# A change to a kernel

A Trainium2 kernel in Tile for eight cores. Each change is traced through the code before it is run; then its result is given, and at the end why.

## The inputs

From the reference program:

~~~python
D_MODEL = 1024
BATCH = 1
SEQ = 256
DEPTH = 1
SSM_EXPAND = 2
D_INNER = SSM_EXPAND * D_MODEL
SSM_HEAD_DIM = 64
SSM_HEADS = D_INNER // SSM_HEAD_DIM
SSM_GROUPS = 4
SSM_STATE = 128
SSM_CONV = 4
SSM_CHUNK = 128
D_CONV = D_INNER + 2 * SSM_GROUPS * SSM_STATE
ATT_HEADS = 16
ATT_HEAD_DIM = 64
ATT_KV_GROUPS = 4
ATT_HPG = ATT_HEADS // ATT_KV_GROUPS
ATT_WIDTH = ATT_HEADS * ATT_HEAD_DIM
KV_WIDTH = ATT_KV_GROUPS * ATT_HEAD_DIM
CMP_BLOCK = 32
CMP_STRIDE = 16
CMP_HIDDEN = 256
SLC_BLOCK = 64
SLC_TOPK = 16
WINDOW = 512
ATT_Q_BLOCK = 64
FORCE_BONUS = 1000.0
N_BRANCH = 2
EPS = 1e-6
NEG_INF = -1e30
IN_SIZES = (D_INNER, D_CONV, SSM_HEADS, ATT_WIDTH, 6 * KV_WIDTH, 3 * ATT_HEADS, ATT_WIDTH, N_BRANCH * D_MODEL)
IN_SPLITS = tuple(int(v) for v in np.cumsum(IN_SIZES)[:-1])
IN_TOTAL = int(sum(IN_SIZES))
kernel_name = 'hybrid_ssd_nsa_griffin_block'
_drawn_inputs = setup_float32
def setup_float32(seed: int = 0) -> dict:
    key = jax.random.key(0)
    ks = jax.random.split(key, 24)
    nl = DEPTH
    def nrm(k, shape, sd):
        return jax.random.normal(k, shape, jnp.float32) * sd
    dt0 = jnp.exp(jax.random.uniform(ks[9], (nl, SSM_HEADS), jnp.float32, math.log(1e-3), math.log(1e-1)))
    fan_cmp = CMP_BLOCK * ATT_HEAD_DIM
    return {
        'x': nrm(ks[0], (BATCH, SEQ, D_MODEL), 1.0),
        'c': nrm(ks[1], (BATCH, D_MODEL), 1.0),
        'w_ada': nrm(ks[2], (nl, D_MODEL, 3 * D_MODEL), 0.5 * D_MODEL ** -0.5),
        'b_ada': nrm(ks[3], (nl, 3 * D_MODEL), 0.01),
        'g_pre': 1.0 + nrm(ks[4], (nl, D_MODEL), 0.05),
        'g_post': 1.0 + nrm(ks[5], (nl, D_MODEL), 0.05),
        'w_in': nrm(ks[6], (nl, D_MODEL, IN_TOTAL), D_MODEL ** -0.5),
        'conv_w': nrm(ks[7], (nl, SSM_CONV, D_CONV), SSM_CONV ** -0.5),
        'conv_b': nrm(ks[8], (nl, D_CONV), 0.01),
        'dt_bias': dt0 + jnp.log(-jnp.expm1(-dt0)),
        'a_log': jnp.log(jax.random.uniform(ks[10], (nl, SSM_HEADS), jnp.float32, 1.0, 16.0)),
        'd_skip': 1.0 + nrm(ks[11], (nl, SSM_HEADS), 0.1),
        'g_ssm_norm': 1.0 + nrm(ks[12], (nl, D_INNER), 0.05),
        'w_ssm_out': nrm(ks[13], (nl, D_INNER, D_MODEL), D_INNER ** -0.5),
        'cmp_pos_k': nrm(ks[14], (nl, CMP_BLOCK, ATT_HEAD_DIM), 0.1),
        'cmp_w1_k': nrm(ks[15], (nl, fan_cmp, CMP_HIDDEN), fan_cmp ** -0.5),
        'cmp_w2_k': nrm(ks[16], (nl, CMP_HIDDEN, ATT_HEAD_DIM), CMP_HIDDEN ** -0.5),
        'cmp_pos_v': nrm(ks[17], (nl, CMP_BLOCK, ATT_HEAD_DIM), 0.1),
        'cmp_w1_v': nrm(ks[18], (nl, fan_cmp, CMP_HIDDEN), fan_cmp ** -0.5),
        'cmp_w2_v': nrm(ks[19], (nl, CMP_HIDDEN, ATT_HEAD_DIM), CMP_HIDDEN ** -0.5),
        'w_nsa_out': nrm(ks[20], (nl, ATT_WIDTH, D_MODEL), ATT_WIDTH ** -0.5),
        'w_out': nrm(ks[21], (nl, D_MODEL, D_MODEL), D_MODEL ** -0.5),
    }
def setup_float32(seed=0):
    import zlib
    import numpy as np
    out = dict(_drawn_inputs(seed))
    spreads = {}
    factors = {'b_ada': 4.38,
     'conv_b': 8.0,
     'd_skip': 2.923,
     'g_ssm_norm': 2.891,
     'cmp_pos_k': 64.0,
     'cmp_pos_v': 6.157,
     'cmp_w1_k': 5.192,
     'cmp_w2_k': 5.071}
    for name, (base, spread) in spreads.items():
        noise = np.random.default_rng([zlib.crc32(name.encode()), seed]).standard_normal(out[name].shape)
        drawn = base * np.exp(spread * noise) if base else spread * noise
        out[name] = jnp.asarray(drawn.astype(out[name].dtype))
    for name, factor in factors.items():
        out[name] = (out[name] * factor).astype(out[name].dtype)
    return out
def setup_inputs():
    return {k: jnp.asarray(v).astype(jnp.bfloat16) for k, v in setup_float32(0).items()}
~~~

## The kernel

This version passes the check below. Parts that the changes do not touch are left out, as marked.

~~~python
from contextlib import ExitStack
import ml_dtypes
import numpy as np
import concourse.bass as bass
from concourse import mybir
BF = mybir.dt.bfloat16
F32 = mybir.dt.float32
ACT = mybir.ActivationFunctionType
ALU = mybir.AluOpType
AX = mybir.AxisListType
ALL = ("core_a", "core_b", "hbm")
GROUPS = [list(range(8))]
EPS = 1e-6
def input_shard_spec():
    return {
        "w_ada": (None, None, ALL),
        "b_ada": (None, ALL),
        "dt_bias": (None, ALL),
        "a_log": (None, ALL),
        "d_skip": (None, ALL),
        "g_ssm_norm": (None, ALL),
        "w_ssm_out": (None, ALL, None),
# ... lines 23 to 27 left out
    }
def _bf(a):
    return np.ascontiguousarray(np.asarray(a, np.float32).astype(ml_dtypes.bfloat16))
def _consts():
    i = np.arange(128)
    k, l = i[:, None], i[None, :]
    ident = (k == l).astype(np.float32)
    tri = (k <= l).astype(np.float32)
    ones = np.ones((128, 128), np.float32)
    ct = np.concatenate(
        [
            tri,
            ones,
            (k > l).astype(np.float32),
            np.where(l > k, -1e30, 0.0),
# ... lines 43 to 64 left out
    kaug[:, :512] = np.tile(np.arange(256), 2)
# ... lines 66 to 72 left out
def kernel(tc, ins, outs):
    nc = tc.nc
    V, S, G, P, SY = nc.vector, nc.scalar, nc.gpsimd, nc.tensor, nc.sync
    ident_n, ct_n, qaug_n, kaug_n, bs_n, e_n = _consts()
    ident_d = nc.inline_tensor(ident_n, "c_ident")
    ct_d = nc.inline_tensor(ct_n, "c_ct")
    qaug_d = nc.inline_tensor(qaug_n, "c_qaug")
    kaug_d = nc.inline_tensor(kaug_n, "c_kaug")
    bs_d = nc.inline_tensor(bs_n, "c_bs")
    e_d = nc.inline_tensor(e_n, "c_e")
    ET = mybir.EngineType
    order = {ET.PE, ET.Activation, ET.DVE, ET.SP, ET.Pool}
    with ExitStack() as st:
        sb = st.enter_context(tc.sbuf_pool(name="sb", bufs=1))
        wk = st.enter_context(tc.sbuf_pool(name="wk", bufs=3))
        psp = st.enter_context(tc.psum_pool(name="psp", bufs=2))
        psb = st.enter_context(tc.psum_pool(name="psb", bufs=3))
        psm = st.enter_context(tc.psum_pool(name="psm", bufs=2))
        psa = st.enter_context(tc.psum_pool(name="psa", bufs=1))
        def T(shape, dt, name):
            return sb.tile(shape, dt, name=name)
        def pp():
            return psp.tile([128, 256], F32, name="pp", tag="pp")
        def big(shape, dt):
            return psb.tile(shape, dt, name="big", tag="big")
        def mm(shape, dt):
            return psm.tile(shape, dt, name="mm", tag="mm")
        ada = T([128, 8, 3], F32, "ada")
        kva = T([64, 8, 272], BF, "kva")
        hg = T([128, 8, 60], BF, "hg")
        ssg = T([128, 8, 2], F32, "ssg")
        yr = T([128, 8, 256], BF, "yr")
        m0x = T([128, 8, 32], BF, "m0x")
        og = T([128, 8, 256], BF, "og")
        m1x = T([128, 8, 32], BF, "m1x")
# ... lines 108 to 110 left out
        st.enter_context(tc.manual_schedule(engines=order))
        sem_of = {t.name: cc.sems[i] for i, t in enumerate(shared)}
        def exchange(out, in_, pattern="R p f -> S p R f", kind="repeat", view=None):
            sem = sem_of[out.name]
            dst = out[:] if view is None else view
            inc = cc.remote_dma_broadcast_einops(dst, in_, remote_sem=sem, **{kind: pattern})
            cc.wait_inc(sem, inc, acquire=[dst])
# ... lines 118 to 121 left out
        pid = SY.partition_id()
        pidg = G.partition_id()
        pidv = V.partition_id()
# ... lines 125 to 134 left out
        ident = T([128, 128], BF, "ident")
        vc8 = T([8, 128], BF, "vc8")
        S.dma_start(out=vc8[:], in_=ins["c"][0].rearrange("(k p) -> k p", p=128))
        S.dma_start(out=ident[:], in_=ident_d[:, :])
        bada = T([1, 384], BF, "bada")
        S.dma_start(out=bada[:], in_=ins["b_ada"][:, :])
        vt_in = T([34, 128], BF, "vt_in")
        S.dma_start(out=vt_in[0:8, :], in_=ins["g_pre"][0].rearrange("(k p) -> k p", p=128))
# ... lines 143 to 156 left out
        win = ins["w_in"][0].rearrange("(k p) n -> p k n", p=128)
        kvv = win[:, :, 6176:7712].rearrange("p k (a b g d) -> p k a b g d", a=3, b=2, g=4)
        bcv = win[:, :, 4096:5120].rearrange("p k (a g n) -> p k a g n", a=2, g=4)
        mgv = win[:, :, 8784:10832].rearrange("p k (a r n) -> p k a r n", a=2, r=8)
        sync_dep = mybir.DependencyInfo(mybir.DependencyClass.Sync, mybir.DependencyReason.DATA)
        flight = []
        def load(out, in_, ahead=6):
            d = SY.dma_start(out=out, in_=in_)
            if out.free_size() * out.partition_size() < 60000:
                return
            if len(flight) >= ahead:
                tc.add_manual_dep(d.ins, flight[-ahead].ins.name, sync_dep, reason="bounded queue")
            flight.append(d)
        def load_halves(out, in_, ahead=6):
            n = out.shape[1] // 2
            for q in range(2):
                load(out[:, n * q : n * q + n], in_[:, n * q : n * q + n], ahead)
# ... lines 174 to 176 left out
        w_t = T([128, 8, 10], BF, "w_t")
        load(w_t[:, :, 0:4], win[:, :, bass.ds(pid * 4 + 5120, 4)])
        dtb = T([128, 4], BF, "dtb")
        load(dtb[:], ins["dt_bias"][0:1, :].broadcast_to([128, 4]))
        alog = T([128, 4], BF, "alog")
        load(alog[:], ins["a_log"][0:1, :].broadcast_to([128, 4]))
        cb = T([1, 512], BF, "cb")
        load(cb[:, 0:256], ins["conv_b"][:, bass.ds(pid * 256, 256)])
        load(
            cb[:, 256:512].rearrange("o (a n) -> o a n", a=2),
            ins["conv_b"][:, 2048:3072].rearrange("o (a g n) -> o a g n", a=2, g=4)[:, :, bass.ds(g, 1), :],
        )
        w_bc = [T([128, 8, 128], BF, f"w_bc{a}") for a in range(2)]
        for a in range(2):
            for q in range(2):
                load(w_bc[a][:, 4 * q : 4 * q + 4], bcv[:, 4 * q : 4 * q + 4, a, bass.ds(g, 1), :])
        w_xs = T([128, 8, 256], BF, "w_xs")
        for q in range(2):
            load(w_xs[:, 4 * q : 4 * q + 4], win[:, 4 * q : 4 * q + 4, bass.ds(pid * 256 + 2048, 256)])
        ct = T([128, 930], BF, "ct")
        load(ct[:], ct_d[:, :])
        w_kk = T([128, 8, 2, 64], BF, "w_kk")
        w_vv = T([128, 8, 2, 64], BF, "w_vv")
        w1 = {}
        w2 = {}
        for n in "kv":
            w1[n] = T([128, 2, 256], BF, "w1" + n)
            load(w1[n][:], ins["cmp_w1_" + n][0].rearrange("(i p) h -> p i h", p=128))
            w2[n] = T([128, 2, 64], BF, "w2" + n)
            load(w2[n][:], ins["cmp_w2_" + n][0].rearrange("(a p) d -> p a d", p=128))
        w_q = T([128, 8, 128], BF, "w_q")
        load_halves(w_q, win[:, :, bass.ds(pid * 128 + 5152, 128)])
        qaT = T([66, 2, 256], BF, "qaT")
        kaT = T([66, 528], BF, "kaT")
        load(qaT[64:66], qaug_d[bass.ds(pid, 1), :, :, :])
        load(kaT[64:66, :], kaug_d[:, :])
        for b in range(2):
            load(w_kk[:, :, b, :], kvv[:, :, 1 + b, 0, bass.ds(g, 1), :])
        w_z = T([128, 8, 256], BF, "w_z")
        load_halves(w_z, win[:, :, bass.ds(pid * 256, 256)])
        for b in range(2):
            load(w_vv[:, :, b, :], kvv[:, :, 1 + b, 1, bass.ds(g, 1), :])
        load(w_t[:, :, 4:10], win[:, :, bass.ds(pid * 6 + 7712, 6)])
        w_za = T([128, 8, 128], BF, "w_za")
        load_halves(w_za, win[:, :, bass.ds(pid * 128 + 7760, 128)])
# ... lines 222 to 238 left out
        T0, SL, NEGM, MCB = ct[:, 0:256], ct[:, 256:384], ct[:, 384:512], ct[:, 512:896]
        ones = ct[:, 128:256]
        qa = [qaT[:, h, :] for h in range(2)]
        ka = [kaT[:, 256 * b : 256 * b + 256] for b in range(2)]
        kca = kaT[:, 512:528]
        wps = psa.tile([128, 256], F32, name="acc", tag="acc")
        def warm(n):
            for _ in range(n):
                P.matmul(wps[:], dum[:, 0:128], dum[:], start=True, stop=True)
# ... lines 248 to 290 left out
        diag = T([128, 16, 128], BF, "diag")
        def dg(ti, t):
            return (t * 2 + ti) if ti < 2 else (8 + t * 2 + ti - 2)
        def mkdiag(ti):
            for t in range(4):
                i = dg(ti, t)
                (G if ti < 2 else V).tensor_scalar(diag[:, i, :], ident[:], vt[:, 16 + i : 17 + i], None, ALU.mult)
# ... lines 298 to 317 left out
        for k in range(8):
# ... lines 319 to 321 left out
            else:
                S.activation(hT[:, k, :], src, ACT.Identity, bias=adaf[:, k : k + 1], scale=s1[:, k : k + 1])
        def projT(w, ps=None):
            ps = pp() if ps is None else ps
            for k in range(8):
                P.matmul(ps[:], w(k), hT[:, k, :], start=(k == 0), stop=(k == 7))
            return ps
        def small(lo, hi):
            tps = mm([128, 2, 6], F32)
            for c in range(2):
                for k in range(8):
                    P.matmul(tps[:, c, 0 : hi - lo], hT[:, k, 128 * c : 128 * c + 128], w_t[:, k, lo:hi], start=(k == 0), stop=(k == 7))
            return tps[:, :, 0 : hi - lo]
        def conv_in(w, ti, dve=False):
            ps = projT(w)
            if dve:
                V.tensor_copy(uc[ti][:, 3:259], ps[:])
            else:
                S.activation(uc[ti][:, 3:259], ps[:], ACT.Copy)
        def conv(ti):
            ps2 = mm([128, 256], F32)
            for t in range(4):
                P.matmul(ps2[:], diag[:, dg(ti, t), :], uc[ti][:, t : t + 256], start=(t == 0), stop=False)
            P.matmul(ps2[:], cb[:, 128 * ti : 128 * ti + 128], onerow[:], start=False, stop=True)
            th = wk.tile([128, 256], F32, name="th", tag="th")
            S.activation(th[:], ps2[:], ACT.Tanh, scale=0.5)
            o = T([128, 256], BF, f"cv{ti}")
            V.scalar_tensor_tensor(o[:], th[:], 1.0, ps2[:], ALU.add, ALU.mult)
            return o
        def silu2(ps, name):
            th = wk.tile([128, 256], F32, name="th", tag="th")
            S.activation(th[:], ps[:], ACT.Tanh, scale=0.5)
            zs = T([128, 256], BF, name)
            V.scalar_tensor_tensor(zs[:], th[:], 1.0, ps[:], ALU.add, ALU.mult)
            return zs
        pps = mm([64, 8], BF)
        for ni in range(2):
            P.transpose(pps[:, 4 * ni : 4 * ni + 4], pos_in[:, 64 * ni : 64 * ni + 64], ident[0:4, 0:4])
        posT = T([64, 8], F32, "posT")
# ... lines 361 to 367 left out
        dtr = T([128, 2, 4], F32, "dtr")
        V.tensor_tensor(dtr[:], dps, dtb[:].unsqueeze(1).broadcast_to([128, 2, 4]), ALU.add)
        dt = T([128, 2, 4], F32, "dt")
        S.activation(dt[:], dtr[:], ACT.Softplus)
        aexp = T([128, 4], F32, "aexp")
        S.activation(aexp[:], alog[:], ACT.Exp)
        conv_in(lambda k: w_bc[0][:, k, :], 2, dve=True)
        V.tensor_copy(posT[:], pps[:])
        conv_in(lambda k: w_bc[1][:, k, :], 3, dve=True)
        dth = T([128, 2, 4], F32, "dth")
        V.tensor_scalar(dth[:], dt[:], 0.5, None, ALU.mult)
        adt = T([128, 2, 4], F32, "adt")
        V.scalar_tensor_tensor(adt[:], dt[:], -1.0, aexp[:].unsqueeze(1).broadcast_to([128, 2, 4]), ALU.mult, ALU.mult)
        slm = T([128, 2, 4, 128], BF, "slm")
        tr1 = T([128, 4, 128], BF, "tr1")
        def seg_in(c, hs):
            for h in hs:
                (G if c else V).tensor_scalar(slm[:, c, h, :], SL, adt[:, c, h : h + 1], None, ALU.mult)
                if c == 0:
                    S.activation(tr1[:, h, :], T0[:, 0:128], ACT.Copy, scale=adt[:, 1, h : h + 1])
        dec0 = T([128, 4, 256], BF, "dec0")
        dec1 = T([128, 4, 128], BF, "dec1")
        def seg0(hp):
            sg = big([128, 2, 256], F32)
            for q in range(2):
                h = 2 * hp + q
                P.matmul(sg[:, q, :], slm[:, 0, h, :], T0, start=True, stop=False)
                P.matmul(sg[:, q, 128:256], ones, tr1[:, h, :], start=False, stop=True)
            S.activation(dec0[:, 2 * hp : 2 * hp + 2, :], sg[:], ACT.Exp)
        seg_in(1, range(4))
        dskh = T([128, 2], F32, "dskh")
        G.tensor_scalar(dskh[:], dsk[:], 0.5, None, ALU.mult)
        ddiag = T([128, 2, 128], BF, "ddiag")
        for j in range(2):
            G.tensor_scalar(ddiag[:, j, :], ident[:], dskh[:, j : j + 1], None, ALU.mult)
        conv_in(lambda k: w_xs[:, k, 0:128], 0)
        bT = conv(2)
        seg_in(0, (0, 1))
        conv_in(lambda k: w_xs[:, k, 128:256], 1)
        cT2 = conv(3)
        KK = {n: T([128, 2, 4, 15], BF, "KK" + n) for n in "kv"}
        for ni, n in enumerate("kv"):
            src = kva[:, ni:8:2, bass.ds(pidv * 4, 240)].rearrange("p g (j u) -> p u g j", u=16)
            for q in range(2):
                pos = posT[:, 4 * ni + q : 4 * ni + q + 3 : 2].unsqueeze(2).unsqueeze(3).broadcast_to([64, 2, 4, 15])
                V.tensor_tensor(KK[n][64 * q : 64 * q + 64], src[:, q : q + 3 : 2], pos, ALU.add)
        qps = projT(lambda k: w_q[:, k, :])
        S.activation(qa[0][0:64, :], qps[0:64, :], ACT.Copy, scale=0.125)
        S.activation(qa[1][0:64, :], qps[64:128, :], ACT.Copy, scale=0.125)
        xs0 = conv(0)
        hps = mm([128, 4, 4, 15], F32)
        for ni, n in enumerate("kv"):
            for a in range(2):
                for i in range(2):
                    P.matmul(hps[:, :, 2 * a + ni, :], w1[n][:, i, 128 * a : 128 * a + 128], KK[n][:, i], start=(i == 0), stop=(i == 1))
        hsb = T([128, 4, 2, 60], BF, "hsb")
        S.activation(hsb[:], hps[:].rearrange("p g a j -> p g (a j)").unsqueeze(2).broadcast_to([128, 4, 2, 60]), ACT.Copy)
        exchange(hg, hsb[:].rearrange("p g q f -> p (g q) f"), "R p S f -> S p R f", "rearrange")
        seg_in(0, (2, 3))
        kps = projT(lambda k: w_kk[:, k].rearrange("p a d -> p (a d)"))
        S.activation(ka[0][0:64, :], kps[0:64, :], ACT.Copy)
        S.activation(ka[1][0:64, :], kps[64:128, :], ACT.Copy)
        xs1 = conv(1)
        xsT = [xs0, xs1]
        Pm = T([128, 2, 2, 2, 256], BF, "Pm")
        Pc = T([128, 2, 2, 16], BF, "Pc")
        rs = T([128, 2, 2, 3], F32, "rs")
        nmx = T([128, 2, 2, 2], F32, "nmx")
        nmc = T([128, 2, 2], F32, "nmc")
        cf = T([128, 2, 2, 3], F32, "cf")
        def score(h, c):
            n = 128 * (c + 1)
            sp = big([128, 2, 256], F32)
            for b in range(2):
                P.matmul(sp[:, b, 0:n], qa[h][:, 128 * c : 128 * c + 128], ka[b][:, 0:n], start=True, stop=False)
                P.matmul(sp[:, b, n - 128 : n], ident[:], NEGM, start=False, stop=True)
            V.tensor_reduce(nmx[:, c, h, :], sp[:, :, 0:n], AX.X, ALU.max, negate=True)
            for b in range(2):
                S.activation(Pm[:, c, h, b, 0:n], sp[:, b, 0:n], ACT.Exp, bias=nmx[:, c, h, b : b + 1], accum_out=rs[:, c, h, 1 + b : 2 + b])
        def cf_scale(h):
            V.reciprocal(cf[:, :, h, 1:3], rs[:, :, h, 1:3])
            V.scalar_tensor_tensor(cf[:, :, h, 1:3], gsig[:, :, h, 1:3], 1.0, cf[:, :, h, 1:3], ALU.add, ALU.mult)
            for c in range(2):
                for b in range(2):
                    n = 128 * (c + 1)
                    V.tensor_scalar(Pm[:, c, h, b, 0:n], Pm[:, c, h, b, 0:n], cf[:, c, h, 1 + b : 2 + b], None, ALU.mult)
        M0 = T([128, 4, 256], BF, "M0")
        M1 = T([128, 4, 128], BF, "M1")
        def mask0(j):
            V.tensor_tensor(M0[:, 2 * j : 2 * j + 2], dec0[:, 2 * j : 2 * j + 2], cbm[:, 0:256].unsqueeze(1).broadcast_to([128, 2, 256]), ALU.mult)
        def mask1(eng, j):
            eng.tensor_tensor(M1[:, 2 * j : 2 * j + 2], dec1[:, 2 * j : 2 * j + 2], cbm[:, 256:384].unsqueeze(1).broadcast_to([128, 2, 128]), ALU.mult)
        seg0(0)
        seg0(1)
        sg = big([128, 4, 128], F32)
        for h in range(4):
            P.matmul(sg[:, h, :], slm[:, 1, h, :], T0[:, 0:128], start=True, stop=True)
        S.activation(dec1[:], sg[:], ACT.Exp)
        z0ps = projT(lambda k: w_z[:, k, 0:128])
        cbps = mm([128, 384], F32)
        P.matmul(cbps[:, 0:256], bT[:, 0:128], cT2[:], start=True, stop=True)
        P.matmul(cbps[:, 256:384], bT[:, 128:256], cT2[:, 128:256], start=True, stop=True)
        cbm = T([128, 384], BF, "cbm")
        V.tensor_tensor(cbm[:], cbps[:], MCB, ALU.mult)
        mask1(G, 1)
        zs0 = silu2(z0ps, "zs0")
        xtp = big([128, 2, 256], BF)
        for j in range(2):
            for c in range(2):
                P.transpose(xtp[:, c, 128 * j : 128 * j + 128], xsT[j][:, 128 * c : 128 * c + 128], ident[:])
        mask0(0)
        mask1(V, 0)
        z1ps = projT(lambda k: w_z[:, k, 128:256])
        xdt = T([128, 2, 4, 64], BF, "xdt")
        for c in range(2):
            V.tensor_tensor(
                xdt[:, c], xtp[:, c, :].rearrange("p (h d) -> p h d", h=4),
                dth[:, c, :].unsqueeze(2).broadcast_to([128, 4, 64]), ALU.mult,
            )
        mask0(1)
        hsum = mm([128, 60], F32)
        for r in range(8):
            P.matmul(hsum[:], ident[:], hg[:, r, :], start=(r == 0), stop=(r == 7))
        zs1 = silu2(z1ps, "zs1")
        zsl = [zs0, zs1]
        hth = T([128, 60], F32, "hth")
        S.activation(hth[:], hsum[:], ACT.Tanh, scale=0.5)
        score(0, 0)
        gsh = T([128, 2], F32, "gsh")
        G.tensor_scalar(gsh[:], vt[:, 32:34], 0.5, None, ALU.mult)
        y2 = T([128, 2, 256], BF, "y2")
        yn = T([128, 2, 256], BF, "yn")
        sq = T([128, 2, 256], BF, "sq")
        def ssd(j):
            yp = psa.tile([128, 256], F32, name="acc", tag="acc")
            for q in range(2):
                h = 2 * j + q
                o = yp[64 * q : 64 * q + 64, :]
                P.matmul(o, ddiag[:, j, 64 * q : 64 * q + 64], xsT[j][:], start=True, stop=False)
                P.matmul(o, xdt[:, 0, h, :], M0[:, h, :], start=False, stop=False)
                P.matmul(o[:, 128:256], xdt[:, 1, h, :], M1[:, h, :], start=False, stop=True)
            V.tensor_tensor(y2[:, j, :], yp[:], zsl[j][:], ALU.mult)
            S.activation(sq[:, j, :], y2[:, j, :], ACT.Square)
        ssd(0)
        hid = T([128, 2, 2, 15], BF, "hid")
        V.scalar_tensor_tensor(hid[:].rearrange("p a n j -> p (a n j)"), hth[:], 1.0, hsum[:], ALU.add, ALU.mult)
        score(0, 1)
        ssd(1)
        for j in range(2):
            V.tensor_scalar(yn[:, j, :], y2[:, j, :], gsh[:, j : j + 1], None, ALU.mult)
        cvps = mm([64, 80], F32)
        for a in range(2):
            P.matmul(cvps[:, 0:15], w2["k"][:, a, :], hid[:, a, 0, :], start=(a == 0), stop=(a == 1))
        for a in range(2):
            P.matmul(cvps[0:15, 16:80], hid[:, a, 1, :], w2["v"][:, a, :], start=(a == 0), stop=(a == 1))
        V.tensor_scalar(kca[0:64, 0:15], cvps[:, 0:15], 0.5, None, ALU.mult)
        vcs = T([15, 64], BF, "vcs")
        V.tensor_scalar(vcs[:], cvps[0:15, 16:80], 0.5, None, ALU.mult)
        ssp = mm([128, 2], F32)
        for c in range(2):
            for j in range(2):
                P.matmul(ssp[:, c : c + 1], sq[:, j, 128 * c : 128 * c + 128], ones[:, 0:1], start=(j == 0), stop=(j == 1))
        ssr = T([128, 2], F32, "ssr")
        ssr_i = S.activation(ssr[:], ssp[:], ACT.Copy)
        exchange(ssg, ssr[:])
        w_o = T([128, 8, 1024], BF, "w_o")
        w_ov = ins["w_out"][0].rearrange("(k p) n -> p k n", p=128)
        first = len(flight)
        for q in range(8):
            load(w_o[:, q : q + 1], w_ov[:, q : q + 1], 2)
        tc.add_manual_dep(flight[first].ins, ssr_i.ins.name, sync_dep, reason="exchange ahead of the load")
        score(1, 0)
        vtps = projT(lambda k: w_vv[:, k].rearrange("p a d -> p (a d)"))
        vT = T([128, 256], BF, "vT")
        S.activation(vT[:], vtps[:], ACT.Copy)
        gps = small(4, 10)
        gsig = T([128, 2, 2, 3], F32, "gsig")
        S.activation(gsig[:].rearrange("p c h b -> p c (h b)"), gps, ACT.Tanh, scale=0.5)
        score(1, 1)
        cf_scale(0)
        scp = mm([128, 2, 2, 16], F32)
        for c in range(2):
            for h in range(2):
                P.matmul(scp[:, c, h, 0:15], qa[h][:, 128 * c : 128 * c + 128], kca[:, 0:15], start=True, stop=False)
                P.matmul(scp[:, c, h, 0:15], ident[:], ct[:, 896 + 16 * c : 896 + 16 * c + 15], start=False, stop=True)
        V.tensor_reduce(nmc[:], scp[:, :, :, 0:15], AX.X, ALU.max, negate=True)
        for c in range(2):
            for h in range(2):
                S.activation(Pc[:, c, h, 0:15], scp[:, c, h, 0:15], ACT.Exp, bias=nmc[:, c, h : h + 1], accum_out=rs[:, c, h, 0:1])
        ys = T([128, 8, 2, 128], BF, "ys")
        def ypart(c, mh):
            ps = big([128, 4, 128], F32)
            for j in range(2):
                P.matmul(ps[:].rearrange("p s m -> p (s m)"), yn[:, j, 128 * c : 128 * c + 128], w_so[:, j, 512 * mh : 512 * mh + 512], start=(j == 0), stop=(j == 1))
            dst = ys[:, 4 * mh : 4 * mh + 4, c, :]
            if mh == 0:
                S.activation(dst, ps[:], ACT.Copy)
            else:
                V.tensor_copy(dst, ps[:])
        ypart(0, 0)
        ypart(0, 1)
        ypart(1, 0)
        ypart(1, 1)
        exchange(yr, ys[:].rearrange("p s c m -> p s (c m)"), "R p S f -> S p R f", "rearrange")
        cf_scale(1)
        vps2 = mm([128, 2, 128], BF)
        for c in range(2):
            P.transpose(vps2[:, c, :], vT[:, 128 * c : 128 * c + 128], ident[:])
        vv = T([128, 2, 128], BF, "vv")
        S.activation(vv[:], vps2[:], ACT.Copy)
        V.reciprocal(cf[:, :, :, 0], rs[:, :, :, 0])
        V.scalar_tensor_tensor(cf[:, :, :, 0], gsig[:, :, :, 0], 1.0, cf[:, :, :, 0], ALU.add, ALU.mult)
        V.tensor_tensor(cf[:, :, :, 0], cf[:, :, :, 0], ct[:, 928:930].unsqueeze(2).broadcast_to([128, 2, 2]), ALU.mult)
        V.tensor_tensor(Pc[:, :, :, 0:15], Pc[:, :, :, 0:15], cf[:, :, :, 0:1].broadcast_to([128, 2, 2, 15]), ALU.mult)
        pts = []
        def ptrans(h):
            ptp = big([128, 2, 384], BF)
            for b in range(2):
                P.transpose(ptp[:, b, 0:128], Pm[:, 0, h, b, 0:128], ident[:])
                P.transpose(ptp[:, b, 128:256], Pm[:, 1, h, b, 0:128], ident[:])
                P.transpose(ptp[:, b, 256:384], Pm[:, 1, h, b, 128:256], ident[:])
            pt = wk.tile([128, 2, 384], BF, name="pt", tag="pt")
            S.activation(pt[:], ptp[:], ACT.Copy) if h == 0 else V.tensor_copy(pt[:], ptp[:])
            pts.append(pt)
        zaps = projT(lambda k: w_za[:, k, :])
        ptrans(0)
        zas = silu2(zaps, "zas")
        pctp = mm([15, 2, 256], BF)
        for c in range(2):
            for h in range(2):
                P.transpose(pctp[:, h, 128 * c : 128 * c + 128], Pc[:, c, h, 0:15], ident[:])
        pct = T([15, 2, 256], BF, "pct")
        S.activation(pct[:], pctp[:], ACT.Copy)
        ptrans(1)
        op = psa.tile([128, 256], F32, name="acc", tag="acc")
        for h in range(2):
            pt = pts[h]
            o = op[64 * h : 64 * h + 64, :]
            P.matmul(o, vcs[:], pct[:, h, :], start=True, stop=False)
            for b in range(2):
                P.matmul(o, vv[:, 0, 64 * b : 64 * b + 64], pt[:, b, 0:256], start=False, stop=False)
                P.matmul(o[:, 128:256], vv[:, 1, 64 * b : 64 * b + 64], pt[:, b, 256:384], start=False, stop=(b == 1))
        on = T([128, 256], BF, "on")
        V.scalar_tensor_tensor(on[:], op[:], 0.25, zas[:], ALU.mult, ALU.mult)
        exchange(og, on[:])
        mgs = []
        for a in range(2):
            mps = projT(lambda k: w_mg[a][:, k, :])
            t = T([128, 256], F32, f"mgs{a}")
            S.activation(t[:], mps[:], ACT.Tanh, scale=0.5)
            mgs.append(t)
# ... lines 619 to 623 left out
        dgr = T([128, 4, 2, 128], BF, "dgr")
# ... lines 625 to 638 left out
        for hf in range(2):
            P.matmul(ggbp[:, 128 * hf : 128 * hf + 128], et[:, hf, :], ggr[:], start=True, stop=True)
        S.activation(ggb[:], ggbp[:], ACT.Copy)
        yps = big([128, 256], F32)
        for c in range(2):
            for r in range(8):
                P.matmul(yps[:, 128 * c : 128 * c + 128], yr[:, r, 128 * c : 128 * c + 128], dgr[:, r // 2, c, :], start=(r == 0), stop=(r == 7))
        m0 = T([128, 256], BF, "m0")
        V.scalar_tensor_tensor(m0[:], mgs[0][:], 1.0, yps[:], ALU.add, ALU.mult)
        exchange(m0x, m0[:].rearrange("p (s t) -> p s t", s=8), "R p S f -> S p R f", "rearrange")
        nps = pp()
        for k in range(8):
            P.matmul(nps[:], w_no[:, k, :], og[:, k, :], start=(k == 0), stop=(k == 7))
        m1 = T([128, 256], BF, "m1")
        V.scalar_tensor_tensor(m1[:], mgs[1][:], 1.0, nps[:], ALU.add, ALU.mult)
        exchange(m1x, m1[:].rearrange("p (s t) -> p s t", s=8), "R p S f -> S p R f", "rearrange")
        ops = psa.tile([128, 256], F32, name="acc", tag="acc")
        for i, mx in enumerate((m0x, m1x)):
            for k in range(8):
                for j in range(4):
                    P.matmul(ops[32 * j : 32 * j + 32, :], mx[:, k, :], w_o[:, k, 256 * j : 256 * j + 256], start=(i == 0 and k == 0), stop=(i == 1 and k == 7), tile_position=(0, 32 * j))
        sso = T([128, 1], F32, "sso")
        S.activation(junk[:, 0:256], ops[:], ACT.Square, accum_out=sso[:])
# ... lines 662 to 677 left out
~~~

## The check

Each version is built for the chip and then run in the instruction-level simulator with its race detector on. The run must end, and the outputs must be finite and agree with the reference within bounds. A version can fail by a data race, a semaphore race, a deadlock, NaN or inf, wrong values, a read of memory that it has not written, or a refusal by the build. The simulator fills memory that was never written with NaN and refuses most reads of bytes that still belong to an earlier tile. Tile gives a tile its slot at its first write; tiles of one tag take their slots in the order in which the code first writes them, while other ready work may be reordered; a deadlock over slots is found when the kernel is built. The race detector takes semaphore waits and drains, with what follows from them, as order. Queue order serves between TensorE's matmuls and transposes, except in the row-tile case below; on another engine it does not order a compute instruction's write after an earlier compute instruction's read, whatever the distance. It also counts as data races, when nothing orders them, two engines on one PSUM bank and 32-partition quadrant, reads included; two matmuls from different row tiles of one tiling mode into one bank and quadrant; and two Pool instructions in which different Q7 cores both read or both write the same 16 partitions, the cores being counted from each operand's start partition. A wait on an engine's compute instruction covers its earlier compute instructions. Most reads of SBUF or PSUM bytes last written under another tensor's name are refused, padding included.

## Change 1, to the kernel above

~~~diff
--- before.py
+++ after.py
@@ -86,8 +86,8 @@
         sb = st.enter_context(tc.sbuf_pool(name="sb", bufs=1))
         wk = st.enter_context(tc.sbuf_pool(name="wk", bufs=3))
         psp = st.enter_context(tc.psum_pool(name="psp", bufs=2))
-        psb = st.enter_context(tc.psum_pool(name="psb", bufs=3))
-        psm = st.enter_context(tc.psum_pool(name="psm", bufs=2))
+        psb = st.enter_context(tc.psum_pool(name="psb", bufs=4))
+        psm = st.enter_context(tc.psum_pool(name="psm", bufs=3))
         psa = st.enter_context(tc.psum_pool(name="psa", bufs=1))
         def T(shape, dt, name):
             return sb.tile(shape, dt, name=name)
@@ -180,6 +180,17 @@
         load(dtb[:], ins["dt_bias"][0:1, :].broadcast_to([128, 4]))
         alog = T([128, 4], BF, "alog")
         load(alog[:], ins["a_log"][0:1, :].broadcast_to([128, 4]))
+        w_kk = T([128, 8, 2, 64], BF, "w_kk")
+        w_q = T([128, 8, 128], BF, "w_q")
+        load_halves(w_q, win[:, :, bass.ds(pid * 128 + 5152, 128)])
+        qaT = T([66, 2, 256], BF, "qaT")
+        kaT = T([66, 528], BF, "kaT")
+        load(qaT[64:66], qaug_d[bass.ds(pid, 1), :, :, :])
+        load(kaT[64:66, :], kaug_d[:, :])
+        for b in range(2):
+            load(w_kk[:, :, b, :], kvv[:, :, 1 + b, 0, bass.ds(g, 1), :])
+        ct = T([128, 930], BF, "ct")
+        load(ct[:], ct_d[:, :])
         cb = T([1, 512], BF, "cb")
         load(cb[:, 0:256], ins["conv_b"][:, bass.ds(pid * 256, 256)])
         load(
@@ -190,13 +201,6 @@
         for a in range(2):
             for q in range(2):
                 load(w_bc[a][:, 4 * q : 4 * q + 4], bcv[:, 4 * q : 4 * q + 4, a, bass.ds(g, 1), :])
-        w_xs = T([128, 8, 256], BF, "w_xs")
-        for q in range(2):
-            load(w_xs[:, 4 * q : 4 * q + 4], win[:, 4 * q : 4 * q + 4, bass.ds(pid * 256 + 2048, 256)])
-        ct = T([128, 930], BF, "ct")
-        load(ct[:], ct_d[:, :])
-        w_kk = T([128, 8, 2, 64], BF, "w_kk")
-        w_vv = T([128, 8, 2, 64], BF, "w_vv")
         w1 = {}
         w2 = {}
         for n in "kv":
@@ -204,14 +208,10 @@
             load(w1[n][:], ins["cmp_w1_" + n][0].rearrange("(i p) h -> p i h", p=128))
             w2[n] = T([128, 2, 64], BF, "w2" + n)
             load(w2[n][:], ins["cmp_w2_" + n][0].rearrange("(a p) d -> p a d", p=128))
-        w_q = T([128, 8, 128], BF, "w_q")
-        load_halves(w_q, win[:, :, bass.ds(pid * 128 + 5152, 128)])
-        qaT = T([66, 2, 256], BF, "qaT")
-        kaT = T([66, 528], BF, "kaT")
-        load(qaT[64:66], qaug_d[bass.ds(pid, 1), :, :, :])
-        load(kaT[64:66, :], kaug_d[:, :])
-        for b in range(2):
-            load(w_kk[:, :, b, :], kvv[:, :, 1 + b, 0, bass.ds(g, 1), :])
+        w_xs = T([128, 8, 256], BF, "w_xs")
+        for q in range(2):
+            load(w_xs[:, 4 * q : 4 * q + 4], win[:, 4 * q : 4 * q + 4, bass.ds(pid * 256 + 2048, 256)])
+        w_vv = T([128, 8, 2, 64], BF, "w_vv")
         w_z = T([128, 8, 256], BF, "w_z")
         load_halves(w_z, win[:, :, bass.ds(pid * 256, 256)])
         for b in range(2):
@@ -371,9 +371,10 @@
         S.activation(dt[:], dtr[:], ACT.Softplus)
         aexp = T([128, 4], F32, "aexp")
         S.activation(aexp[:], alog[:], ACT.Exp)
-        conv_in(lambda k: w_bc[0][:, k, :], 2, dve=True)
+        qps = projT(lambda k: w_q[:, k, :])
+        V.tensor_scalar(qa[0][0:64, :], qps[0:64, :], 0.125, None, ALU.mult)
+        V.tensor_scalar(qa[1][0:64, :], qps[64:128, :], 0.125, None, ALU.mult)
         V.tensor_copy(posT[:], pps[:])
-        conv_in(lambda k: w_bc[1][:, k, :], 3, dve=True)
         dth = T([128, 2, 4], F32, "dth")
         V.tensor_scalar(dth[:], dt[:], 0.5, None, ALU.mult)
         adt = T([128, 2, 4], F32, "adt")
@@ -394,41 +395,15 @@
                 P.matmul(sg[:, q, :], slm[:, 0, h, :], T0, start=True, stop=False)
                 P.matmul(sg[:, q, 128:256], ones, tr1[:, h, :], start=False, stop=True)
             S.activation(dec0[:, 2 * hp : 2 * hp + 2, :], sg[:], ACT.Exp)
-        seg_in(1, range(4))
         dskh = T([128, 2], F32, "dskh")
         G.tensor_scalar(dskh[:], dsk[:], 0.5, None, ALU.mult)
         ddiag = T([128, 2, 128], BF, "ddiag")
         for j in range(2):
             G.tensor_scalar(ddiag[:, j, :], ident[:], dskh[:, j : j + 1], None, ALU.mult)
-        conv_in(lambda k: w_xs[:, k, 0:128], 0)
-        bT = conv(2)
-        seg_in(0, (0, 1))
-        conv_in(lambda k: w_xs[:, k, 128:256], 1)
-        cT2 = conv(3)
-        KK = {n: T([128, 2, 4, 15], BF, "KK" + n) for n in "kv"}
-        for ni, n in enumerate("kv"):
-            src = kva[:, ni:8:2, bass.ds(pidv * 4, 240)].rearrange("p g (j u) -> p u g j", u=16)
-            for q in range(2):
-                pos = posT[:, 4 * ni + q : 4 * ni + q + 3 : 2].unsqueeze(2).unsqueeze(3).broadcast_to([64, 2, 4, 15])
-                V.tensor_tensor(KK[n][64 * q : 64 * q + 64], src[:, q : q + 3 : 2], pos, ALU.add)
-        qps = projT(lambda k: w_q[:, k, :])
-        S.activation(qa[0][0:64, :], qps[0:64, :], ACT.Copy, scale=0.125)
-        S.activation(qa[1][0:64, :], qps[64:128, :], ACT.Copy, scale=0.125)
-        xs0 = conv(0)
-        hps = mm([128, 4, 4, 15], F32)
-        for ni, n in enumerate("kv"):
-            for a in range(2):
-                for i in range(2):
-                    P.matmul(hps[:, :, 2 * a + ni, :], w1[n][:, i, 128 * a : 128 * a + 128], KK[n][:, i], start=(i == 0), stop=(i == 1))
-        hsb = T([128, 4, 2, 60], BF, "hsb")
-        S.activation(hsb[:], hps[:].rearrange("p g a j -> p g (a j)").unsqueeze(2).broadcast_to([128, 4, 2, 60]), ACT.Copy)
-        exchange(hg, hsb[:].rearrange("p g q f -> p (g q) f"), "R p S f -> S p R f", "rearrange")
-        seg_in(0, (2, 3))
+        seg_in(1, range(4))
         kps = projT(lambda k: w_kk[:, k].rearrange("p a d -> p (a d)"))
         S.activation(ka[0][0:64, :], kps[0:64, :], ACT.Copy)
         S.activation(ka[1][0:64, :], kps[64:128, :], ACT.Copy)
-        xs1 = conv(1)
-        xsT = [xs0, xs1]
         Pm = T([128, 2, 2, 2, 256], BF, "Pm")
         Pc = T([128, 2, 2, 16], BF, "Pc")
         rs = T([128, 2, 2, 3], F32, "rs")
@@ -457,42 +432,88 @@
             V.tensor_tensor(M0[:, 2 * j : 2 * j + 2], dec0[:, 2 * j : 2 * j + 2], cbm[:, 0:256].unsqueeze(1).broadcast_to([128, 2, 256]), ALU.mult)
         def mask1(eng, j):
             eng.tensor_tensor(M1[:, 2 * j : 2 * j + 2], dec1[:, 2 * j : 2 * j + 2], cbm[:, 256:384].unsqueeze(1).broadcast_to([128, 2, 128]), ALU.mult)
+        conv_in(lambda k: w_bc[0][:, k, :], 2, dve=True)
+        score(0, 0)
+        conv_in(lambda k: w_bc[1][:, k, :], 3, dve=True)
+        bT = conv(2)
+        score(0, 1)
+        KK = {n: T([128, 2, 4, 15], BF, "KK" + n) for n in "kv"}
+        for ni, n in enumerate("kv"):
+            src = kva[:, ni:8:2, bass.ds(pidv * 4, 240)].rearrange("p g (j u) -> p u g j", u=16)
+            for q in range(2):
+                pos = posT[:, 4 * ni + q : 4 * ni + q + 3 : 2].unsqueeze(2).unsqueeze(3).broadcast_to([64, 2, 4, 15])
+                V.tensor_tensor(KK[n][64 * q : 64 * q + 64], src[:, q : q + 3 : 2], pos, ALU.add)
+        cT2 = conv(3)
+        hps = mm([128, 4, 4, 15], F32)
+        for ni, n in enumerate("kv"):
+            for a in range(2):
+                for i in range(2):
+                    P.matmul(hps[:, :, 2 * a + ni, :], w1[n][:, i, 128 * a : 128 * a + 128], KK[n][:, i], start=(i == 0), stop=(i == 1))
+        hsb = T([128, 4, 2, 60], BF, "hsb")
+        S.activation(hsb[:], hps[:].rearrange("p g a j -> p g (a j)").unsqueeze(2).broadcast_to([128, 4, 2, 60]), ACT.Copy)
+        exchange(hg, hsb[:].rearrange("p g q f -> p (g q) f"), "R p S f -> S p R f", "rearrange")
+        seg_in(0, (0, 1))
+        conv_in(lambda k: w_xs[:, k, 0:128], 0)
+        score(1, 0)
+        conv_in(lambda k: w_xs[:, k, 128:256], 1)
+        xs0 = conv(0)
+        seg_in(0, (2, 3))
+        score(1, 1)
+        cbps = mm([128, 384], F32)
+        P.matmul(cbps[:, 0:256], bT[:, 0:128], cT2[:], start=True, stop=True)
+        P.matmul(cbps[:, 256:384], bT[:, 128:256], cT2[:, 128:256], start=True, stop=True)
+        cbm = T([128, 384], BF, "cbm")
+        V.tensor_tensor(cbm[:], cbps[:], MCB, ALU.mult)
         seg0(0)
+        xs1 = conv(1)
+        xsT = [xs0, xs1]
         seg0(1)
         sg = big([128, 4, 128], F32)
         for h in range(4):
             P.matmul(sg[:, h, :], slm[:, 1, h, :], T0[:, 0:128], start=True, stop=True)
         S.activation(dec1[:], sg[:], ACT.Exp)
-        z0ps = projT(lambda k: w_z[:, k, 0:128])
-        cbps = mm([128, 384], F32)
-        P.matmul(cbps[:, 0:256], bT[:, 0:128], cT2[:], start=True, stop=True)
-        P.matmul(cbps[:, 256:384], bT[:, 128:256], cT2[:, 128:256], start=True, stop=True)
-        cbm = T([128, 384], BF, "cbm")
-        V.tensor_tensor(cbm[:], cbps[:], MCB, ALU.mult)
+        mask0(0)
         mask1(G, 1)
-        zs0 = silu2(z0ps, "zs0")
+        gps = small(4, 10)
+        gsig = T([128, 2, 2, 3], F32, "gsig")
+        S.activation(gsig[:].rearrange("p c h b -> p c (h b)"), gps, ACT.Tanh, scale=0.5)
+        vtps = projT(lambda k: w_vv[:, k].rearrange("p a d -> p (a d)"))
+        vT = T([128, 256], BF, "vT")
+        S.activation(vT[:], vtps[:], ACT.Copy)
         xtp = big([128, 2, 256], BF)
         for j in range(2):
             for c in range(2):
                 P.transpose(xtp[:, c, 128 * j : 128 * j + 128], xsT[j][:, 128 * c : 128 * c + 128], ident[:])
-        mask0(0)
         mask1(V, 0)
-        z1ps = projT(lambda k: w_z[:, k, 128:256])
+        mask0(1)
         xdt = T([128, 2, 4, 64], BF, "xdt")
         for c in range(2):
             V.tensor_tensor(
                 xdt[:, c], xtp[:, c, :].rearrange("p (h d) -> p h d", h=4),
                 dth[:, c, :].unsqueeze(2).broadcast_to([128, 4, 64]), ALU.mult,
             )
-        mask0(1)
+        z0ps = projT(lambda k: w_z[:, k, 0:128])
+        cf_scale(0)
         hsum = mm([128, 60], F32)
         for r in range(8):
             P.matmul(hsum[:], ident[:], hg[:, r, :], start=(r == 0), stop=(r == 7))
+        hth = T([128, 60], F32, "hth")
+        S.activation(hth[:], hsum[:], ACT.Tanh, scale=0.5)
+        zs0 = silu2(z0ps, "zs0")
+        hid = T([128, 2, 2, 15], BF, "hid")
+        V.scalar_tensor_tensor(hid[:].rearrange("p a n j -> p (a n j)"), hth[:], 1.0, hsum[:], ALU.add, ALU.mult)
+        z1ps = projT(lambda k: w_z[:, k, 128:256])
+        cvps = mm([64, 80], F32)
+        for a in range(2):
+            P.matmul(cvps[:, 0:15], w2["k"][:, a, :], hid[:, a, 0, :], start=(a == 0), stop=(a == 1))
+        for a in range(2):
+            P.matmul(cvps[0:15, 16:80], hid[:, a, 1, :], w2["v"][:, a, :], start=(a == 0), stop=(a == 1))
+        V.tensor_scalar(kca[0:64, 0:15], cvps[:, 0:15], 0.5, None, ALU.mult)
+        vcs = T([15, 64], BF, "vcs")
+        V.tensor_scalar(vcs[:], cvps[0:15, 16:80], 0.5, None, ALU.mult)
+        cf_scale(1)
         zs1 = silu2(z1ps, "zs1")
         zsl = [zs0, zs1]
-        hth = T([128, 60], F32, "hth")
-        S.activation(hth[:], hsum[:], ACT.Tanh, scale=0.5)
-        score(0, 0)
         gsh = T([128, 2], F32, "gsh")
         G.tensor_scalar(gsh[:], vt[:, 32:34], 0.5, None, ALU.mult)
         y2 = T([128, 2, 256], BF, "y2")
@@ -508,21 +529,48 @@
                 P.matmul(o[:, 128:256], xdt[:, 1, h, :], M1[:, h, :], start=False, stop=True)
             V.tensor_tensor(y2[:, j, :], yp[:], zsl[j][:], ALU.mult)
             S.activation(sq[:, j, :], y2[:, j, :], ACT.Square)
+        pts = []
+        def ptrans(h):
+            ptp = big([128, 2, 384], BF)
+            for b in range(2):
+                P.transpose(ptp[:, b, 0:128], Pm[:, 0, h, b, 0:128], ident[:])
+                P.transpose(ptp[:, b, 128:256], Pm[:, 1, h, b, 0:128], ident[:])
+                P.transpose(ptp[:, b, 256:384], Pm[:, 1, h, b, 128:256], ident[:])
+            pt = wk.tile([128, 2, 384], BF, name="pt", tag="pt")
+            S.activation(pt[:], ptp[:], ACT.Copy) if h == 0 else V.tensor_copy(pt[:], ptp[:])
+            pts.append(pt)
         ssd(0)
-        hid = T([128, 2, 2, 15], BF, "hid")
-        V.scalar_tensor_tensor(hid[:].rearrange("p a n j -> p (a n j)"), hth[:], 1.0, hsum[:], ALU.add, ALU.mult)
-        score(0, 1)
+        ptrans(0)
         ssd(1)
         for j in range(2):
             V.tensor_scalar(yn[:, j, :], y2[:, j, :], gsh[:, j : j + 1], None, ALU.mult)
-        cvps = mm([64, 80], F32)
-        for a in range(2):
-            P.matmul(cvps[:, 0:15], w2["k"][:, a, :], hid[:, a, 0, :], start=(a == 0), stop=(a == 1))
-        for a in range(2):
-            P.matmul(cvps[0:15, 16:80], hid[:, a, 1, :], w2["v"][:, a, :], start=(a == 0), stop=(a == 1))
-        V.tensor_scalar(kca[0:64, 0:15], cvps[:, 0:15], 0.5, None, ALU.mult)
-        vcs = T([15, 64], BF, "vcs")
-        V.tensor_scalar(vcs[:], cvps[0:15, 16:80], 0.5, None, ALU.mult)
+        scp = mm([128, 2, 2, 16], F32)
+        for c in range(2):
+            for h in range(2):
+                P.matmul(scp[:, c, h, 0:15], qa[h][:, 128 * c : 128 * c + 128], kca[:, 0:15], start=True, stop=False)
+                P.matmul(scp[:, c, h, 0:15], ident[:], ct[:, 896 + 16 * c : 896 + 16 * c + 15], start=False, stop=True)
+        V.tensor_reduce(nmc[:], scp[:, :, :, 0:15], AX.X, ALU.max, negate=True)
+        for c in range(2):
+            for h in range(2):
+                S.activation(Pc[:, c, h, 0:15], scp[:, c, h, 0:15], ACT.Exp, bias=nmc[:, c, h : h + 1], accum_out=rs[:, c, h, 0:1])
+        vps2 = mm([128, 2, 128], BF)
+        for c in range(2):
+            P.transpose(vps2[:, c, :], vT[:, 128 * c : 128 * c + 128], ident[:])
+        vv = T([128, 2, 128], BF, "vv")
+        S.activation(vv[:], vps2[:], ACT.Copy)
+        V.reciprocal(cf[:, :, :, 0], rs[:, :, :, 0])
+        V.scalar_tensor_tensor(cf[:, :, :, 0], gsig[:, :, :, 0], 1.0, cf[:, :, :, 0], ALU.add, ALU.mult)
+        V.tensor_tensor(cf[:, :, :, 0], cf[:, :, :, 0], ct[:, 928:930].unsqueeze(2).broadcast_to([128, 2, 2]), ALU.mult)
+        V.tensor_tensor(Pc[:, :, :, 0:15], Pc[:, :, :, 0:15], cf[:, :, :, 0:1].broadcast_to([128, 2, 2, 15]), ALU.mult)
+        zaps = projT(lambda k: w_za[:, k, :])
+        ptrans(1)
+        zas = silu2(zaps, "zas")
+        pctp = mm([15, 2, 256], BF)
+        for c in range(2):
+            for h in range(2):
+                P.transpose(pctp[:, h, 128 * c : 128 * c + 128], Pc[:, c, h, 0:15], ident[:])
+        pct = T([15, 2, 256], BF, "pct")
+        S.activation(pct[:], pctp[:], ACT.Copy)
         ssp = mm([128, 2], F32)
         for c in range(2):
             for j in range(2):
@@ -530,30 +578,21 @@
         ssr = T([128, 2], F32, "ssr")
         ssr_i = S.activation(ssr[:], ssp[:], ACT.Copy)
         exchange(ssg, ssr[:])
+        op = psa.tile([128, 256], F32, name="acc", tag="acc")
+        for h in range(2):
+            pt = pts[h]
+            o = op[64 * h : 64 * h + 64, :]
+            P.matmul(o, vcs[:], pct[:, h, :], start=True, stop=False)
+            for b in range(2):
+                P.matmul(o, vv[:, 0, 64 * b : 64 * b + 64], pt[:, b, 0:256], start=False, stop=False)
+                P.matmul(o[:, 128:256], vv[:, 1, 64 * b : 64 * b + 64], pt[:, b, 256:384], start=False, stop=(b == 1))
+        on = T([128, 256], BF, "on")
+        V.scalar_tensor_tensor(on[:], op[:], 0.25, zas[:], ALU.mult, ALU.mult)
+        exchange(og, on[:])
         w_o = T([128, 8, 1024], BF, "w_o")
         w_ov = ins["w_out"][0].rearrange("(k p) n -> p k n", p=128)
-        first = len(flight)
         for q in range(8):
-            load(w_o[:, q : q + 1], w_ov[:, q : q + 1], 2)
-        tc.add_manual_dep(flight[first].ins, ssr_i.ins.name, sync_dep, reason="exchange ahead of the load")
-        score(1, 0)
-        vtps = projT(lambda k: w_vv[:, k].rearrange("p a d -> p (a d)"))
-        vT = T([128, 256], BF, "vT")
-        S.activation(vT[:], vtps[:], ACT.Copy)
-        gps = small(4, 10)
-        gsig = T([128, 2, 2, 3], F32, "gsig")
-        S.activation(gsig[:].rearrange("p c h b -> p c (h b)"), gps, ACT.Tanh, scale=0.5)
-        score(1, 1)
-        cf_scale(0)
-        scp = mm([128, 2, 2, 16], F32)
-        for c in range(2):
-            for h in range(2):
-                P.matmul(scp[:, c, h, 0:15], qa[h][:, 128 * c : 128 * c + 128], kca[:, 0:15], start=True, stop=False)
-                P.matmul(scp[:, c, h, 0:15], ident[:], ct[:, 896 + 16 * c : 896 + 16 * c + 15], start=False, stop=True)
-        V.tensor_reduce(nmc[:], scp[:, :, :, 0:15], AX.X, ALU.max, negate=True)
-        for c in range(2):
-            for h in range(2):
-                S.activation(Pc[:, c, h, 0:15], scp[:, c, h, 0:15], ACT.Exp, bias=nmc[:, c, h : h + 1], accum_out=rs[:, c, h, 0:1])
+            load(w_o[:, q : q + 1], w_ov[:, q : q + 1], 3)
         ys = T([128, 8, 2, 128], BF, "ys")
         def ypart(c, mh):
             ps = big([128, 4, 128], F32)
@@ -569,47 +608,6 @@
         ypart(1, 0)
         ypart(1, 1)
         exchange(yr, ys[:].rearrange("p s c m -> p s (c m)"), "R p S f -> S p R f", "rearrange")
-        cf_scale(1)
-        vps2 = mm([128, 2, 128], BF)
-        for c in range(2):
-            P.transpose(vps2[:, c, :], vT[:, 128 * c : 128 * c + 128], ident[:])
-        vv = T([128, 2, 128], BF, "vv")
-        S.activation(vv[:], vps2[:], ACT.Copy)
-        V.reciprocal(cf[:, :, :, 0], rs[:, :, :, 0])
-        V.scalar_tensor_tensor(cf[:, :, :, 0], gsig[:, :, :, 0], 1.0, cf[:, :, :, 0], ALU.add, ALU.mult)
-        V.tensor_tensor(cf[:, :, :, 0], cf[:, :, :, 0], ct[:, 928:930].unsqueeze(2).broadcast_to([128, 2, 2]), ALU.mult)
-        V.tensor_tensor(Pc[:, :, :, 0:15], Pc[:, :, :, 0:15], cf[:, :, :, 0:1].broadcast_to([128, 2, 2, 15]), ALU.mult)
-        pts = []
-        def ptrans(h):
-            ptp = big([128, 2, 384], BF)
-            for b in range(2):
-                P.transpose(ptp[:, b, 0:128], Pm[:, 0, h, b, 0:128], ident[:])
-                P.transpose(ptp[:, b, 128:256], Pm[:, 1, h, b, 0:128], ident[:])
-                P.transpose(ptp[:, b, 256:384], Pm[:, 1, h, b, 128:256], ident[:])
-            pt = wk.tile([128, 2, 384], BF, name="pt", tag="pt")
-            S.activation(pt[:], ptp[:], ACT.Copy) if h == 0 else V.tensor_copy(pt[:], ptp[:])
-            pts.append(pt)
-        zaps = projT(lambda k: w_za[:, k, :])
-        ptrans(0)
-        zas = silu2(zaps, "zas")
-        pctp = mm([15, 2, 256], BF)
-        for c in range(2):
-            for h in range(2):
-                P.transpose(pctp[:, h, 128 * c : 128 * c + 128], Pc[:, c, h, 0:15], ident[:])
-        pct = T([15, 2, 256], BF, "pct")
-        S.activation(pct[:], pctp[:], ACT.Copy)
-        ptrans(1)
-        op = psa.tile([128, 256], F32, name="acc", tag="acc")
-        for h in range(2):
-            pt = pts[h]
-            o = op[64 * h : 64 * h + 64, :]
-            P.matmul(o, vcs[:], pct[:, h, :], start=True, stop=False)
-            for b in range(2):
-                P.matmul(o, vv[:, 0, 64 * b : 64 * b + 64], pt[:, b, 0:256], start=False, stop=False)
-                P.matmul(o[:, 128:256], vv[:, 1, 64 * b : 64 * b + 64], pt[:, b, 256:384], start=False, stop=(b == 1))
-        on = T([128, 256], BF, "on")
-        V.scalar_tensor_tensor(on[:], op[:], 0.25, zas[:], ALU.mult, ALU.mult)
-        exchange(og, on[:])
         mgs = []
         for a in range(2):
             mps = projT(lambda k: w_mg[a][:, k, :])
@@ -639,21 +637,21 @@
         for hf in range(2):
             P.matmul(ggbp[:, 128 * hf : 128 * hf + 128], et[:, hf, :], ggr[:], start=True, stop=True)
         S.activation(ggb[:], ggbp[:], ACT.Copy)
-        yps = big([128, 256], F32)
-        for c in range(2):
-            for r in range(8):
-                P.matmul(yps[:, 128 * c : 128 * c + 128], yr[:, r, 128 * c : 128 * c + 128], dgr[:, r // 2, c, :], start=(r == 0), stop=(r == 7))
-        m0 = T([128, 256], BF, "m0")
-        V.scalar_tensor_tensor(m0[:], mgs[0][:], 1.0, yps[:], ALU.add, ALU.mult)
-        exchange(m0x, m0[:].rearrange("p (s t) -> p s t", s=8), "R p S f -> S p R f", "rearrange")
         nps = pp()
         for k in range(8):
             P.matmul(nps[:], w_no[:, k, :], og[:, k, :], start=(k == 0), stop=(k == 7))
         m1 = T([128, 256], BF, "m1")
         V.scalar_tensor_tensor(m1[:], mgs[1][:], 1.0, nps[:], ALU.add, ALU.mult)
         exchange(m1x, m1[:].rearrange("p (s t) -> p s t", s=8), "R p S f -> S p R f", "rearrange")
+        yps = big([128, 256], F32)
+        for c in range(2):
+            for r in range(8):
+                P.matmul(yps[:, 128 * c : 128 * c + 128], yr[:, r, 128 * c : 128 * c + 128], dgr[:, r // 2, c, :], start=(r == 0), stop=(r == 7))
+        m0 = T([128, 256], BF, "m0")
+        V.scalar_tensor_tensor(m0[:], mgs[0][:], 1.0, yps[:], ALU.add, ALU.mult)
+        exchange(m0x, m0[:].rearrange("p (s t) -> p s t", s=8), "R p S f -> S p R f", "rearrange")
         ops = psa.tile([128, 256], F32, name="acc", tag="acc")
-        for i, mx in enumerate((m0x, m1x)):
+        for i, mx in enumerate((m1x, m0x)):
             for k in range(8):
                 for j in range(4):
                     P.matmul(ops[32 * j : 32 * j + 32, :], mx[:, k, :], w_o[:, k, 256 * j : 256 * j + 256], start=(i == 0 and k == 0), stop=(i == 1 and k == 7), tile_position=(0, 32 * j))
~~~

### Trace

1. The diff, hunk by hunk.
 - Pools: `psb` goes from `bufs=3` to `bufs=4`, and `psm` from `bufs=2` to `bufs=3`. `psp` (2) and `psa` (1) stay.
 - Loads: `w_kk`, `w_q`, `qaT`, `kaT` and `ct` move up. `w_xs` and `w_vv` move down.
 - Q projection: moves ahead of the convolutions, and its two scalings go from ScalarE to VectorE.
 - Middle: `conv_in`, `conv`, KK, `hps`, the `hg` exchange and the four `score` calls are reordered. `cbps`, `gsig`, `vT`, `hid`, `cvps` and `cf_scale` move up.
 - Attention: `ptrans`, `vv`, `zaps`, `pctp`, `op` and the `og` exchange move ahead of `ypart`, and `scp` moves up.
 - `w_o`: the load window is 3 instead of 2, and the manual dependency on `ssr_i` is removed.
 - End: `nps`/`m1` go ahead of `yps`/`m0`, and the `ops` loop takes `(m1x, m0x)`.

2. Do the pools still fit in PSUM? By the Trainium skill's page "PSUM — Partial Sum Buffer", there are 128 partitions × 16 KiB, that is 8 banks of 2 KiB per partition. Each pool shown has one tag: `pp` in `psp`, `big` in `psb`, `mm` in `psm`, `acc` in `psa`. A PSUM slot for tiles of up to 2 KiB per partition is padded to one bank, and a tag owns `bufs` slots.
 - Before: 2 + 3 + 2 + 1 = 8 banks, 16384 bytes, exactly full.
 - After: 2 + 4 + 3 + 1 = 10 banks, 20480 bytes, which is 4096 over.

3. Could smaller tiles make it fit? The raw sizes per partition are: `pp` 256 × 4 = 1024 bytes; `big` `[128, 2, 256]` F32 = 2048; the largest `mm` printed, `[128, 384]` F32, = 1536; `acc` 1024. Unpadded, the sum is 2048 + 8192 + 4608 + 1024 = 15872 bytes, under 16384. That layout is not available: slots are padded to a bank, so two live tiles never share one. Packed tiles would also straddle bank edges: with 1536-byte `mm` slots one after another, the second would span bytes 1536 to 3072, while the same page limits one matmul output to one bank. The padded count of 10 stands.

4. Could lifetimes rescue it? All four pools are entered on the same `ExitStack` with `st.enter_context`, so they are open together to the end. No pool closes to hand its banks to another. Left-out lines cannot lower `bufs` of the printed pools; any further tag would only add banks. This is a failure at build.

5. The load hunk: does any reader lose its bytes? `ct` is loaded before its slices `T0`, `SL`, `NEGM` are used. `qaT[64:66]` and `kaT[64:66, :]` are still loaded, while rows 0 to 63 come from `qps` and `kps`. `w_vv` is created before its two loads. Every moved name has its writer ahead of its first read.

6. Are the new VectorE scalings legal? `V.tensor_scalar(qa[1][0:64, :], qps[64:128, :], 0.125, None, ALU.mult)` has one PSUM input, an immediate, and a bf16 SBUF output. The Trainium skill's PSUM page allows VectorE at most one PSUM tensor input, and here there is one. The start partitions 64 and 0 differ only between input and output; the hang clause concerns two SBUF inputs. `qps` keeps its bank until both reads are done, since Tile tracks the accesses. Legal.

7. The scores: does `score(0, 0)` see everything? `Pm`, `rs`, `nmx` and `cf` are created above it. `ka[0]` and `ka[1]` are copied from `kps` just before. At c = 0, n = 128: `sp[:, b, 0:128]` gets the product, and the mask adds at 0:128. At c = 1, n = 256, the mask goes to 128:256. `score(1, 1)` is the fourth call, and both c of each h are written before `cf_scale(h)`. `gsig` is now written before `cf_scale(0)`. Closed.

8. SSD and the masks: `seg0(0)` needs heads 0 and 1 of `slm[:, 0]` and `tr1`, given by `seg_in(0, (0, 1))`; `seg0(1)` needs heads 2 and 3, given by `seg_in(0, (2, 3))`. Both precede. `cbm` is written before `mask0(0)` and `mask1(G, 1)`; `dec1` likewise. `xsT` is set before `xtp`. `zsl` and `gsh` precede `ssd(0)` and the `yn` loop.

9. The compressed branch: `hsum` reads `hg` after its exchange; `hid` follows `hth`; `cvps` writes columns 0:15 over 64 rows and 16:80 over 15 rows as before; `kca` and `vcs` precede `scp` and `op`. `Pc` columns 0:15 are written by the Exp, then scaled, then transposed. `pts` receives h = 0 and then h = 1 before `op` indexes it, so indices 0 and 1 match their heads.

10. `w_o` and the exchanges: the removed dependency put the first load behind `ssr_i`. The loads write a fresh `w_o`, whose readers in `ops` are tracked by Tile, so the removed edge was for timing. With window 3, each large load waits for the one three back in `flight`; that chain only points backward. Semaphores are chosen by tile name through `sem_of[out.name]`, so swapping `og`/`yr` and `m0x`/`m1x` does not pair an increment with another's wait. Inside `exchange` the call order is unchanged.

11. The final sum: i = 0 now takes `m1x` with `start` at k = 0, i = 1 takes `m0x` with `stop` at k = 7. Addition over 16 terms per column tile is the same set in another order. No changed values beyond rounding.

12. Weighing: the reordered dataflow closes everywhere it was traced. The pool hunk does not: 10 one-bank slots against 8 banks, certain on every schedule and met when memory is assigned, before any instruction runs. The only doubt is whether the builder reserves all `bufs` slots in whole banks; the earlier sum of exactly 8 agrees with that reading. The forecast is a refusal for lack of PSUM space.

Verdict before the run: the build refuses it (chance of passing: 4 in 100).

### Result

The version was refused by the build.

~~~text
ValueError: Not enough space for pool "psm" with 6 kb per partition, max_allocated=0 in MemoryType.PSUM. There was 2 banks left
Pool allocated at kernel.py:102
~~~

## Trying a fix

Step 2 found this fault. The message stops at `psm`, whose 6 kb are three 2 KiB banks: `psp` with 2 and `psb` with 4 leave 2 of 8. `psa` still needs one, so `psb` and `psm` must together hold five; 3 and 2 serve every printed lifetime.

~~~diff
--- before.py
+++ after.py
@@ -87,6 +87,6 @@
         wk = st.enter_context(tc.sbuf_pool(name="wk", bufs=3))
         psp = st.enter_context(tc.psum_pool(name="psp", bufs=2))
-        psb = st.enter_context(tc.psum_pool(name="psb", bufs=4))
-        psm = st.enter_context(tc.psum_pool(name="psm", bufs=3))
+        psb = st.enter_context(tc.psum_pool(name="psb", bufs=3))
+        psm = st.enter_context(tc.psum_pool(name="psm", bufs=2))
         psa = st.enter_context(tc.psum_pool(name="psa", bufs=1))
         def T(shape, dt, name):
~~~

The total becomes 2 + 3 + 2 + 1 = 8 banks. The new risk is a slot deadlock in the reordered code. `hsum` is last read by `hid` before `cvps` is written, `pps` shares its time with only the likely `mm` tile behind `dps`, and each `big` tile in the reordered code is consumed before the next. `z0ps` is read before `z1ps` starts. The reordering and the wider `w_o` window remain; a race hidden by the refusal is the remaining doubt. Chance of passing: 86 in 100.

The patched version passed the check.

The run confirms that 3 and 2 fit, with the reordering kept; it was not run on a chip. The patch cures the fault and gives up both added slots. "`psb` and `psm` must together hold five" should read at most five. "`z0ps` is read before `z1ps` starts" holds in code order only: `psp` has two slots, so `z1ps` need not wait. The `mm` tile behind `dps` was guessed from left-out lines.

## Why change 1 failed

The deciding rule is the bank count: the Trainium skill's PSUM page gives 8 banks of 2 KiB per partition, a slot here takes a whole bank, and pools open together add up. Before the change these lines were protected by a sum of exactly 8, with no bank to spare. Restoring only one of the two lines would still leave at least 9.

On a chip. The build refuses this version, so no program exists and nothing reaches a chip.

The trace in hindsight. The forecast was right. Step 2 decided it, and step 4 added that the four pools stay open together. Step 5 is inexact in one detail: it says that rows 0 to 63 come from `qps` and `kps`, but in columns 512 to 526 of `kaT` those rows come from `cvps`, through `kca`.

The doubt left in step 12, whether the builder reserves all `bufs` slots in whole banks, is settled: three `psm` slots were counted at 2 KiB each, although the largest printed `mm` tile is 1536 bytes.

Steps 5 to 11, which found the reordered dataflow sound, were not tested by the refused build. The patched version keeps that reordering, and its pass agrees with them, though no run tested a single hunk alone. Step 10 on `exchange` rested partly on left-out lines.

To carry over. When a change raises `bufs` on a PSUM pool, add up the banks of every PSUM pool open at the same time, with `bufs` slots for each tag and one bank per slot for tiles of up to 2 KiB per partition, and compare the sum with 8 before tracing any reordering in the same diff.
